# A change to a kernel

A Trainium2 kernel in Tile. Each change is traced through the code before it is run; then its result is given, and at the end why.

## The inputs

From the reference program:

~~~python
D_MODEL = 1024
BATCH = 1
SEQ = 512
DEPTH = 2
GRID_W = 64
D_GROUP = 256
N_GROUPS = 4
D_MIX = N_GROUPS * D_GROUP
HEAD_DIM = 64
CONV_A_WIDTH = 31
CONV_B_WIDTH = 3
SWA_Q_HEADS = D_GROUP // HEAD_DIM
SWA_KV_HEADS = 2
SWA_WINDOW = 128
SWA_BLOCK = 128
NA_HEADS = D_GROUP // HEAD_DIM
NA_KH_MAX = 8
NA_KW = 16
ROPE_THETA = 10000.0
EPS = 1e-6
NEG_INF = -1e30
SPLIT_SIZES = (
    D_GROUP, D_GROUP, D_GROUP,
    D_GROUP, D_GROUP, D_GROUP, D_GROUP,
    SWA_Q_HEADS * HEAD_DIM, SWA_KV_HEADS * HEAD_DIM,
    SWA_KV_HEADS * HEAD_DIM, D_GROUP,
    NA_HEADS * HEAD_DIM, NA_HEADS * HEAD_DIM,
    NA_HEADS * HEAD_DIM, D_GROUP,
)
D_IN = sum(SPLIT_SIZES)
POOL_GROUPS = 4
POOL_GROUP_DIM = D_MODEL // 16
POOL_WIDTH = POOL_GROUPS * POOL_GROUP_DIM
POOL_WINDOWS = (2, 4, 8, 16)
MLA_HEADS = 8
MLA_NOPE_DIM = D_MODEL // 16
MLA_ROPE_DIM = D_MODEL // 32
MLA_V_DIM = D_MODEL // 16
MLA_Q_RANK = 3 * D_MODEL // 8
MLA_KV_RANK = D_MODEL // 4
Q_BLOCK = 128
LRU_HEADS = 4
def setup_inputs(seed=0):
    out = dict(first_inputs(seed))
    for name, value in second_inputs(seed + 1).items():
        if name != "x":
            out[name + "_2"] = value
    return out
def setup_inputs(seed=0):
    import zlib
    import numpy as np
    out = dict(_drawn_inputs(seed))
    spreads = {}
    factors = {'conv_a_b': 4.096,
     'ln_a_g': 3.239,
     'ln_a_b': 8.0,
     'swa_sink': 8.0,
     'na_rpb': 8.0,
     'g_q_2': 8.0,
     'g_kv_2': 6.788,
     'b_lru_a_2': 48.336,
     'b_lru_x_2': 23.309,
     'b_gate_2': 8.0}
    for name, (base, spread) in spreads.items():
        noise = np.random.default_rng([zlib.crc32(name.encode()), seed]).standard_normal(out[name].shape)
        drawn = base * np.exp(spread * noise) if base else spread * noise
        out[name] = __import__('jax').numpy.asarray(drawn.astype(out[name].dtype))
    for name, factor in factors.items():
        out[name] = (out[name] * factor).astype(out[name].dtype)
    return out
~~~

## The kernel

This version passes the check below.

~~~python
from contextlib import ExitStack
import numpy as np
import concourse.bass as bass
import concourse.tile as tile
from concourse import mybir
from concourse._compat import with_exitstack
F32 = mybir.dt.float32
F32R = mybir.dt.float32r
I32 = mybir.dt.int32
AF = mybir.ActivationFunctionType
ALU = mybir.AluOpType
AX = mybir.AxisListType
PSUM = bass.MemoryType.PSUM
P = 128
S = 512
D = 1024
KD = D // P
DEPTH = 2
EPS = 1e-6
NEG = -1e30
FLOOR = -3.0e38
CH = 1024
WORK = 11
PROBS = 2
RAW, WBUF = 2, 2
AU, AV, AZ, BB, BC, BX, BZ, CQ, CK, CV, CZ, DQ, DK, DV, DZ = 0, 2, 4, 6, 8, 10, 12, 14, 16, 17, 18, 20, 22, 24, 26
SWA_ORDER = (0, 2, 1, 3)
_VECS = [
    ("norm_g", DEPTH, D), ("conv_a_b", DEPTH, 256), ("ln_a_g", DEPTH, 256), ("ln_a_b", DEPTH, 256),
    ("final_norm_g", 1, D), ("g_mix_2", DEPTH, D), ("pool_scale_2", DEPTH, 256), ("g_q_2", DEPTH, 384),
    ("g_kv_2", DEPTH, 256), ("conv_b_2", DEPTH, 256), ("b_lru_a_2", DEPTH, 256), ("b_lru_x_2", DEPTH, 256),
    ("lru_lambda_2", DEPTH, 256), ("b_gate_2", DEPTH, 3072), ("g_ffn_2", DEPTH, D), ("g_final_2", 1, D),
]
_CONVS = [("conv_a_w", DEPTH, 31), ("conv_b_w", DEPTH, 3), ("conv_w_2", DEPTH, 4)]
VCOL = {}
_n = 0
for _name, _l, _w in _VECS:
    VCOL[_name] = (_n, _w // P)
    _n += _l * _w // P
for _name, _l, _w in _CONVS:
    VCOL[_name] = (_n, 2 * _w)
    _n += _l * 2 * _w
NVEC = _n
@with_exitstack
def two_blocks(ctx: ExitStack, tc: tile.TileContext, g: dict):
    nc = tc.nc
    V, A, G, T = nc.vector, nc.scalar, nc.gpsimd, nc.tensor
    cst = ctx.enter_context(tc.tile_pool(name="cst", bufs=1))
    wp = ctx.enter_context(tc.tile_pool(name="wp", bufs=1))
    ap_ = ctx.enter_context(tc.tile_pool(name="act", bufs=1))
    ps = ctx.enter_context(tc.tile_pool(name="ps", bufs=1, space=PSUM))
    cnt = [0]
    def uniq(n):
        cnt[0] += 1
        return f"{n}_{cnt[0]}"
    def work(n="w", shape=(P, S), dt=F32):
        return ap_.tile(list(shape), dt, tag="work", name=uniq(n), bufs=WORK)
    def gate(n="g", shape=(P, S), dt=F32):
        return ap_.tile(list(shape), dt, tag="gate", name=uniq(n), bufs=16)
    def hl(n="hl", dt=F32R):
        return ap_.tile([P, S], dt, tag="hl", name=uniq(n), bufs=32)
    def small(n="s", dt=F32):
        return ap_.tile([P, 8], dt, tag="small", name=uniq(n), bufs=24)
    def mmps(n="mm"):
        return ps.tile([P, S], F32, tag="mm", name=uniq(n), bufs=3)
    def auxps(n="aux"):
        return ps.tile([P, S], F32, tag="aux", name=uniq(n), bufs=1)
    def scps(n="sc"):
        return ps.tile([P, S], F32, tag="sc", name=uniq(n), bufs=2)
    def tps(n="t"):
        return ps.tile([P, S], F32, tag="t", name=uniq(n), bufs=1)
    def ops(n="o"):
        return ps.tile([P, S], F32, tag="o", name=uniq(n), bufs=1)
    x = [ap_.tile([P, S], F32, tag=f"x{k}", name=f"x{k}", bufs=1) for k in range(KD)]
    vec = cst.tile([P, NVEC], F32, name="vec")
    nc.sync.dma_start(out=vec, in_=g["vec"])
    nc.sync.dma_start(out=x[0], in_=g["xT"][0:P, :])
    def col(name, l, c):
        o, w = VCOL[name]
        o += l * w + c
        return vec[:, o : o + 1]
    def const(name, shape, queue=nc.sync):
        t = cst.tile(list(shape), F32, name="c_" + name)
        queue.dma_start(out=t, in_=g[name])
        return t
    ones = cst.tile([P, P], F32, name="ones")
    G.memset(ones, 1.0)
    mean256 = cst.tile([P, P], F32, name="mean256")
    G.memset(mean256, 1.0 / 256)
    ident_r = cst.tile([P, P], F32R, name="ident_r")
    def split(src, hi, lo, scale=None, n=None):
        if scale is None:
            A.activation(hi, src, AF.Copy)
            V.tensor_tensor(lo, src, hi.bitcast(F32), op=ALU.subtract)
        else:
            A.activation(hi, src, AF.Copy, scale=scale)
            V.scalar_tensor_tensor(lo, src, scale, hi.bitcast(F32), op0=ALU.mult, op1=ALU.subtract)
    def split_tile(src, scale=None, n="h"):
        hi, lo = hl(n + "h"), hl(n + "l")
        split(src, hi, lo, scale)
        return hi, lo
    def weights(dram, kk, m):
        n = kk * m
        raw = wp.tile([P, CH], F32, tag="raw", name=uniq("raw"), bufs=RAW)
        nc.sync.dma_start(out=raw[:, :n], in_=dram)
        hi = wp.tile([P, CH], F32R, tag="whi", name=uniq("whi"), bufs=WBUF)
        lo = wp.tile([P, CH], F32R, tag="wlo", name=uniq("wlo"), bufs=WBUF)
        split(raw[:, :n], hi[:, :n], lo[:, :n])
        h = hi[:, :n].rearrange("p (k m) -> p k m", k=kk)
        l = lo[:, :n].rearrange("p (k m) -> p k m", k=kk)
        return h, l
    def mm3(out, terms):
        n = len(terms)
        for i, ((wh, wl), (xh, xl)) in enumerate(terms):
            T.matmul(out, lhsT=wh, rhs=xh, start=(i == 0), stop=False)
            T.matmul(out, lhsT=wh, rhs=xl, start=False, stop=False)
            T.matmul(out, lhsT=wl, rhs=xh, start=False, stop=(i == n - 1))
    def gemm(dram, xs, out=None, w=None):
        kk = len(xs)
        h, l = w or weights(dram, kk, P)
        out = mmps() if out is None else out
        mm3(out, [((h[:, k, :], l[:, k, :]), xs[k]) for k in range(kk)])
        return out
    def token_sums(parts):
        p = auxps("ss")
        for i, t in enumerate(parts):
            T.matmul(p, lhsT=ones, rhs=t, start=(i == 0), stop=(i == len(parts) - 1))
        ss, junk = small("ss"), work("pick")
        for b in range(4):
            V.tensor_tensor_reduce(out=junk[:, b * P : (b + 1) * P], in0=p[:, b * P : (b + 1) * P], in1=ident, scale=1.0,
                                   scalar=0.0, op0=ALU.mult, op1=ALU.add, accum_out=ss[:, b : b + 1])
        return ss[:, :4]
    def mean_eps(ss, n):
        v = small("v")[:, :4]
        V.tensor_scalar(v, ss, 1.0 / n, EPS, op0=ALU.mult, op1=ALU.add)
        return v
    def rsqrt(v):
        y, t = small("y")[:, :4], small("t")[:, :4]
        V.tensor_scalar(y.bitcast(I32), v.bitcast(I32), 1, None, op0=ALU.arith_shift_right)
        V.tensor_scalar(y.bitcast(I32), y.bitcast(I32), -1.0, float(0x5F3759DF), op0=ALU.mult, op1=ALU.add)
        for _ in range(3):
            V.tensor_tensor(t, y, y, op=ALU.mult)
            V.scalar_tensor_tensor(t, t, -0.5, v, op0=ALU.mult, op1=ALU.mult)
            V.scalar_tensor_tensor(y, t, 1.5, y, op0=ALU.add, op1=ALU.mult)
        return y
    def spread(y, n="rstd"):
        yh, yl = small("yh", dt=F32R)[:, :4], small("yl", dt=F32R)[:, :4]
        V.tensor_copy(yh, y)
        V.tensor_tensor(yl, y, yh.bitcast(F32), op=ALU.subtract)
        p = auxps("sp")
        for b in range(4):
            o = p[:, b * P : (b + 1) * P]
            T.matmul(o, lhsT=yh[:, b : b + 1].to_broadcast([P, P]), rhs=ident_r, start=True, stop=False)
            T.matmul(o, lhsT=yl[:, b : b + 1].to_broadcast([P, P]), rhs=ident_r, start=False, stop=True)
        r = ap_.tile([P, S], F32, tag="rstd", name=uniq(n), bufs=3)
        A.activation(r, p, AF.Copy)
        return r
    def rstd_of(parts, n):
        return spread(rsqrt(mean_eps(token_sums(parts), n)))
    class SumSq:
        def __init__(self, eng=G):
            self.acc, self.last, self.eng = None, None, eng
        def add(self, src, scale=1.0):
            sq = work("sq")
            A.activation(sq, src, AF.Square, scale=scale)
            if self.last is not None:
                if self.acc is None:
                    self.acc = self.last
                else:
                    new = work("sqa")
                    self.eng.tensor_tensor(new, self.acc, self.last, op=ALU.add)
                    self.acc = new
            self.last = sq
        def parts(self, at_once=False):
            if self.acc is None:
                return [self.last]
            if at_once:
                return [self.acc, self.last]
            new = work("sqa")
            V.tensor_tensor(new, self.acc, self.last, op=ALU.add)
            return [new]
    def transpose_into(out, in_):
        T.matmul(out, lhsT=in_, rhs=ident, is_transpose=True, start=True, stop=True)
    def rope(t, pm, cos, sin, out):
        rot = auxps("rot")
        T.matmul(rot, lhsT=pm, rhs=t, start=True, stop=True)
        a, b = work("ra"), work("rb")
        V.tensor_tensor(a, t, cos, op=ALU.mult)
        V.tensor_tensor(b, rot, sin, op=ALU.mult)
        V.tensor_tensor(out, a, b, op=ALU.add)
    class Probs:
        def __init__(self, keys):
            self.keys = keys
            self.off = [0]
            for b0, b1 in keys:
                self.off.append(self.off[-1] + (b1 - b0) * P)
        def rows(self, i):
            return self.p[:, self.off[i] : self.off[i + 1]]
        def block(self, i, b):
            o = self.off[i] + (b - self.keys[i][0]) * P
            return self.p[:, o : o + P]
        def softmax(self, score, mask_of, scale, sinks=None, norm=A):
            self.p = ap_.tile([P, 10 * P], F32, tag="prob", name=uniq("p"), bufs=PROBS)
            m, sm = small("m")[:, :4], small("sm")[:, :4]
            for i, (b0, b1) in enumerate(self.keys):
                sc = scps()
                n = (b1 - b0) * P
                score(sc[:, :n], i, b0, b1)
                V.tensor_tensor_reduce(out=self.rows(i), in0=sc[:, :n], in1=mask_of(i), scale=1.0, scalar=FLOOR,
                                       op0=ALU.add, op1=ALU.max, accum_out=m[:, i : i + 1])
                if i == 1:
                    yield
            nm = small("nm")[:, :4]
            if sinks is None:
                V.tensor_scalar(nm, m, -scale, None, op0=ALU.mult)
            else:
                V.tensor_scalar(nm, m, -scale, sinks[1], op0=ALU.mult, op1=ALU.min)
            yield
            for i in range(4):
                A.activation(self.rows(i), self.rows(i), AF.Exp, bias=nm[:, i : i + 1], scale=scale,
                             accum_out=sm[:, i : i + 1])
            if sinks is not None:
                es = small("es")[:, :4]
                A.activation(es, nm, AF.Exp, bias=sinks[0])
                V.tensor_tensor(sm, sm, es, op=ALU.add)
            rs = small("rs")[:, :4]
            V.reciprocal(rs, sm)
            for i in range(4):
                if norm is A:
                    A.activation(self.rows(i), self.rows(i), AF.Copy, scale=rs[:, i : i + 1])
                else:
                    V.tensor_scalar(self.rows(i), self.rows(i), rs[:, i : i + 1], None, op0=ALU.mult)
            yield
    def pv_blocks(pr, v, out):
        for i, (b0, b1) in enumerate(pr.keys):
            n = (b1 - b0) * P
            pt = tps()
            for b in range(b0, b1):
                transpose_into(pt[:, (b - b0) * P : (b - b0 + 1) * P], pr.block(i, b))
            pts = ap_.tile([P, S], F32, tag="pth", name=uniq("pt"), bufs=2)
            A.activation(pts[:, :n], pt[:, :n], AF.Copy)
            for b in range(b0, b1):
                T.matmul(out[:, i * P : (i + 1) * P], lhsT=v(b), rhs=pts[:, (b - b0) * P : (b - b0 + 1) * P],
                         start=(b == b0), stop=(b == b1 - 1))
            if i % 2:
                yield
    def pv_band(pr, v, out):
        for b in range(4):
            q0, q1 = max(b - 1, 0), min(b + 2, 4)
            w = (q1 - q0) * P
            pt = tps()
            for i in range(q0, q1):
                transpose_into(pt[:, (i - q0) * P : (i - q0 + 1) * P], pr.block(i, b))
            hi = ap_.tile([P, S], F32R, tag="pth", name=uniq("pth"), bufs=2)
            lo = ap_.tile([P, S], F32R, tag="ptl", name=uniq("ptl"), bufs=2)
            split(pt[:, :w], hi[:, :w], lo[:, :w])
            vv = v(b)
            seen = q1 if b in (0, 3) else b + 1
            T.matmul(out[:, q0 * P : seen * P], lhsT=vv, rhs=hi[:, : (seen - q0) * P], start=(b == 0), stop=False)
            if seen < q1:
                T.matmul(out[:, seen * P : q1 * P], lhsT=vv, rhs=hi[:, (seen - q0) * P : w], start=False, stop=False)
            T.matmul(out[:, q0 * P : q1 * P], lhsT=vv, rhs=lo[:, :w], start=False, stop=(b == 3))
            if b % 2:
                yield
    def gated(z_ps, R):
        z = work("z")
        V.tensor_tensor(z, z_ps, R, op=ALU.mult)
        t = work("tz")
        A.activation(t, z, AF.Tanh, scale=0.5)
        zz = work("zz")
        V.scalar_tensor_tensor(zz, t, 1.0, z, op0=ALU.add, op1=ALU.mult)
        return zz
    def scaled(p, R, n="e", alloc=work):
        t = alloc(n)
        V.tensor_tensor(t, p, R, op=ALU.mult)
        return t
    first_w = weights(g["w_in"][0, CQ], KD, P)
    for k in range(1, KD):
        nc.sync.dma_start(out=x[k], in_=g["xT"][k * P : (k + 1) * P, :])
    ident = const("ident", (P, P))
    sq = SumSq(V)
    xs = []
    for k in range(KD):
        xs.append(split_tile(x[k], col("norm_g", 0, k), "x"))
        sq.add(x[k])
    hvec = cst.tile([P, NVEC], F32, name="hvec")
    V.tensor_scalar(hvec, vec, 0.5, None, op0=ALU.mult)
    def hcol(name, l, c):
        o, w = VCOL[name]
        o += l * w + c
        return hvec[:, o : o + 1]
    A.activation(ident_r, ident, AF.Copy)
    R = rstd_of(sq.parts(), D)
    pm64 = const("pm64", (P, P))
    swa_mask = const("swa_mask", (P, 3 * P))
    sink = cst.tile([P, 2 * 4], F32, name="sink")
    nc.sync.dma_start(out=sink, in_=g["sink"].to_broadcast([P, 8]))
    nsink = cst.tile([P, 2 * 4], F32, name="nsink")
    V.tensor_scalar(nsink, sink, -1.0, None, op0=ALU.mult)
    pm32 = const("pm32", (P, P), nc.gpsimd)
    mla_mask = const("mla_mask", (P, 4 * P), nc.gpsimd)
    hvec = cst.tile([P, NVEC], F32, name="hvec")
    V.tensor_scalar(hvec, vec, 0.5, None, op0=ALU.mult)
    def hcol(name, l, c):
        o, w = VCOL[name]
        o += l * w + c
        return hvec[:, o : o + 1]
    A.activation(ident_r, ident, AF.Copy)
    R = rstd_of(sq.parts(), D)
    pm64 = const("pm64", (P, P))
    pm32 = const("pm32", (P, P))
    swa_mask = const("swa_mask", (P, 3 * P))
    mla_mask = const("mla_mask", (P, 4 * P))
    sink = cst.tile([P, 2 * 4], F32, name="sink")
    nc.gpsimd.dma_start(out=sink, in_=g["sink"].to_broadcast([P, 8]))
    nsink = cst.tile([P, 2 * 4], F32, name="nsink")
    V.tensor_scalar(nsink, sink, -1.0, None, op0=ALU.mult)
    class Side:
        def __init__(self, pieces):
            self.pieces, self.got = dict(pieces), {}
            self.order = [n for n, _ in pieces]
        def __getitem__(self, name):
            if name not in self.got:
                self.got[name] = self.pieces[name]()
            return self.got[name]
        def beside(self, main, steps, taps=(), per=0):
            taps = iter(taps)
            done = 0
            for n, _ in enumerate(main):
                while done < len(self.order) and done * steps <= n * len(self.order):
                    self[self.order[done]]
                    done += 1
                for _ in range(per):
                    next(taps, lambda: None)()
            for name in self.order:
                self[name]
    for l in range(DEPTH):
        cos, sin = hl("cos", F32), hl("sin", F32)
        nc.gpsimd.dma_start(out=cos, in_=g["cos64"])
        nc.gpsimd.dma_start(out=sin, in_=g["sin64"])
        def proj(c):
            return gemm(g["w_in"][l, c], xs)
        y = [None] * 8
        def finish_y(c, src):
            y[c] = split_tile(src, None, "y")
        def values(t, alloc, n):
            tp = tps()
            for b in range(4):
                transpose_into(tp[:, b * P : (b + 1) * P], t[:, b * P : (b + 1) * P])
            tp = tp.rearrange("p (b w) -> p b w", b=4)
            out = []
            for j in range(2):
                v = alloc(n)
                vv = v.rearrange("p (b w) -> p b w", b=4)
                split(tp[:, :, 64 * j : 64 * j + 64], vv[:, :, :64], vv[:, :, 64:])
                out.append(v)
            return out
        def queries(t, alloc, n):
            out = []
            for j in range(2):
                q = alloc(n)
                a, b = slice(64 * j, 64 * j + 64), slice(64 - 64 * j, 128 - 64 * j)
                split(t[a], q[a], q[b])
                out.append(q)
            return out
        def keys(t, alloc, n):
            kh = alloc(n)
            A.activation(kh, t, AF.Copy)
            out = [kh]
            for j in range(2):
                k = alloc(n)
                a, b = slice(64 * j, 64 * j + 64), slice(64 - 64 * j, 128 - 64 * j)
                V.tensor_tensor(k[a], t[a], kh[a].bitcast(F32), op=ALU.subtract)
                A.activation(k[b], t[a], AF.Copy)
                out.append(k)
            return out
        def band(i):
            return max(i - 1, 0), min(i + 2, 4)
        band_keys = [band(i) for i in range(4)]
        def scores(q, k, j):
            a = slice(64 * j, 64 * j + 64)
            def f(out, i, b0, b1):
                qi, bs = slice(i * P, (i + 1) * P), slice(b0 * P, b1 * P)
                T.matmul(out, lhsT=q[j][a, qi], rhs=k[0][a, bs], start=True, stop=False)
                T.matmul(out, lhsT=q[j][:, qi], rhs=k[1 + j][:, bs], start=False, stop=True)
            return f
        def swa_m(i):
            b0, b1 = band(i)
            return swa_mask[:, (b0 - i + 1) * P : (b1 - i + 1) * P]
        def halves(o, dst, rows):
            u = work("oh")
            A.activation(u[rows], o[64:], AF.Copy)
            V.tensor_tensor(dst[rows], o[:64], u[rows], op=ALU.add)
        def g32(n):
            return gate(n, dt=F32R)
        cq = []
        for c in range(2):
            t = scaled(gemm(g["w_in"][l, CQ + c], xs, w=first_w if l + c == 0 else None), R, "cq")
            r = work("cqr")
            rope(t, pm64, cos, sin, r)
            cq.append(queries(r, hl, "cqx"))
        t = scaled(proj(CK), R, "ck")
        r = work("ckr")
        rope(t, pm64, cos, sin, r)
        ck = keys(r, hl, "ckx")
        cv = values(scaled(proj(CV), R, "cv"), hl, "cvx")
        hc, taps = [], []
        def tap(acc, pad, c, k):
            V.scalar_tensor_tensor(acc, pad[:, k : k + S], hcol("conv_a_w", l, c * 31 + k), acc,
                                   op0=ALU.mult, op1=ALU.add)
        for c in range(2):
            v = scaled(proj(AV + c), R, "av")
            t = work("avt")
            A.activation(t, v, AF.Tanh, scale=0.5)
            u = scaled(proj(AU + c), R, "au")
            pad = ap_.tile([P, S + 30], F32, tag="pad", name=uniq("pad"), bufs=3)
            G.memset(pad[:, :15], 0.0)
            G.memset(pad[:, S + 15 :], 0.0)
            V.scalar_tensor_tensor(pad[:, 15 : S + 15], t, 1.0, u, op0=ALU.add, op1=ALU.mult)
            acc = ap_.tile([P, S], F32, tag="hc", name=uniq("hc"), bufs=2)
            V.tensor_scalar(acc, pad[:, 0:S], hcol("conv_a_w", l, c * 31), col("conv_a_b", l, c),
                            op0=ALU.mult, op1=ALU.add)
            for k in range(1, 31):
                taps.append(lambda acc=acc, pad=pad, c=c, k=k: tap(acc, pad, c, k))
            hc.append(acc)
        def swa(side):
            for c in range(2):
                ot = work("oc")
                for j in range(2):
                    h = 4 * l + SWA_ORDER[2 * c + j]
                    pr = Probs(band_keys)
                    yield from pr.softmax(scores(cq[c], ck, j), swa_m, 0.125, (sink[:, h : h + 1], nsink[:, h : h + 1]))
                    o = ops()
                    yield from pv_band(pr, lambda b: cv[j][:, b * P : (b + 1) * P], o)
                    halves(o, ot, slice(64 * j, 64 * j + 64))
                V.tensor_tensor(ot, ot, side["zc", c], op=ALU.mult)
                finish_y(4 + c, ot)
        def scaled_tiles(p, n):
            t = work(n)
            V.tensor_tensor(t.rearrange("p (j r c) -> p r j c", j=4, r=8), p.rearrange("p (r j c) -> p r j c", j=4, r=8),
                            R.rearrange("p (r j c) -> p r j c", j=4, r=8), op=ALU.mult)
            return t
        def na(side):
            for c in range(2):
                ot = work("od")
                for j in range(2):
                    mid, ends = side["bias", c][j]
                    pr = Probs(band_keys)
                    yield from pr.softmax(scores(side["dq", c], side["dk", c], j),
                                          lambda i: ends[:, :256] if i == 0 else ends[:, 256:] if i == 3 else mid[:, :384], 1.0)
                    o = ops()
                    dv = side["dv", c]
                    yield from pv_band(pr, lambda b: dv[j][:, b * P : (b + 1) * P], o)
                    halves(o, ot, slice(64 * j, 64 * j + 64))
                yt = work("yd")
                V.tensor_tensor(yt.rearrange("p (r j c) -> p r j c", j=4, r=8), ot.rearrange("p (j r c) -> p r j c", j=4, r=8),
                                side["zd", c].rearrange("p (r j c) -> p r j c", j=4, r=8), op=ALU.mult)
                finish_y(6 + c, yt)
        def biases(c):
            out = []
            for h in (2 * c, 2 * c + 1):
                mid, ends = gate("bmid"), gate("bends")
                nc.gpsimd.dma_start(out=mid[:, :384], in_=g["rpb"][l, h, :, :384])
                nc.gpsimd.dma_start(out=ends, in_=g["rpb"][l, h, :, 384:])
                out.append((mid, ends))
            return out
        def scaled_keys(c):
            t = scaled_tiles(proj(DK + c), "dkr")
            A.activation(t, t, AF.Copy, scale=0.125)
            return keys(t, g32, "dk")
        def conv_b(c):
            xb = scaled(proj(BX + c), R, "bx")
            cb = scaled(proj(BC + c), R, "bc")
            pad = ap_.tile([P, S + 30], F32, tag="pad", name=uniq("padb"), bufs=3)
            G.memset(pad[:, :1], 0.0)
            G.memset(pad[:, S + 1 : S + 2], 0.0)
            V.tensor_tensor(pad[:, 1 : S + 1], cb, xb, op=ALU.mult)
            return pad
        def gate_b(c):
            pad = side["xb", c]
            acc = work("convb")
            V.tensor_scalar(acc, pad[:, 0:S], col("conv_b_w", l, c * 3), None, op0=ALU.mult)
            for k in range(1, 3):
                V.scalar_tensor_tensor(acc, pad[:, k : k + S], col("conv_b_w", l, c * 3 + k), acc,
                                       op0=ALU.mult, op1=ALU.add)
            bg = scaled(proj(BB + c), R, "bb")
            V.tensor_tensor(bg, acc, bg, op=ALU.mult)
            return bg
        def finish_b(c):
            zz = gated(proj(BZ + c), R)
            V.tensor_tensor(zz, side["hb", c], zz, op=ALU.mult)
            finish_y(2 + c, zz)
        def layer_norm():
            for t in taps:
                t()
            mu = auxps("mu")
            for c in range(2):
                T.matmul(mu, lhsT=mean256, rhs=hc[c], start=(c == 0), stop=(c == 1))
            ssq = SumSq()
            for c in range(2):
                V.tensor_tensor(hc[c], hc[c], mu, op=ALU.subtract)
                ssq.add(hc[c])
            rl = rstd_of(ssq.parts(), 256)
            for c in range(2):
                V.tensor_tensor(hc[c], hc[c], rl, op=ALU.mult)
                t = work("lnt")
                A.activation(t, hc[c], AF.Tanh, bias=hcol("ln_a_b", l, c), scale=hcol("ln_a_g", l, c))
                V.tensor_scalar(hc[c], hc[c], hcol("ln_a_g", l, c), hcol("ln_a_b", l, c), op0=ALU.mult, op1=ALU.add)
                V.scalar_tensor_tensor(hc[c], t, 1.0, hc[c], op0=ALU.add, op1=ALU.mult)
        def finish_a(c):
            side["ln", 0]
            zz = gated(proj(AZ + c), R)
            V.tensor_tensor(zz, hc[c], zz, op=ALU.mult)
            finish_y(c, zz)
        made = {
            "zc": lambda c: gated(proj(CZ + c), R),
            "bias": biases,
            "dq": lambda c: queries(scaled_tiles(proj(DQ + c), "dq"), g32, "dq"),
            "dk": scaled_keys,
            "dv": lambda c: values(scaled_tiles(proj(DV + c), "dv"), g32, "dv"),
            "zd": lambda c: gated(proj(DZ + c), R),
            "xb": conv_b, "hb": gate_b, "yb": finish_b, "ya": finish_a, "ln": lambda c: layer_norm(),
        }
        order = ["zc0", "bias0", "dq0", "zc1", "dk0", "dv0", "xb0", "hb0", "yb0", "zd0", "bias1", "dq1", "dk1", "dv1", "ln0",
                 "xb1", "hb1", "zd1", "yb1", "ya0", "ya1"]
        side = Side([((n[:-1], int(n[-1])), lambda n=n: made[n[:-1]](int(n[-1]))) for n in order])
        taps = iter(taps)
        def attention():
            yield from swa(side)
            yield from na(side)
        side.beside(attention(), 8 * 5, taps, 2)
        sq = SumSq()
        last = l == DEPTH - 1
        sqf = SumSq() if last else None
        nxs = []
        for m in range(KD):
            p = gemm(g["w_out"][l, m], y)
            V.scalar_tensor_tensor(x[m], p, 0.5, x[m], op0=ALU.mult, op1=ALU.add)
            sq.add(x[m])
            if last:
                V.tensor_scalar(x[m], x[m], col("final_norm_g", 0, m), None, op0=ALU.mult)
                sqf.add(x[m])
                nxs.append(split_tile(x[m], col("g_mix_2", 0, m), "x"))
            else:
                nxs.append(split_tile(x[m], col("norm_g", l + 1, m), "x"))
        xs = nxs
        v1 = mean_eps(token_sums(sq.parts()), D)
        if not last:
            R = spread(rsqrt(v1))
        else:
            v2 = small("v2")[:, :4]
            V.tensor_scalar(v2, token_sums(sqf.parts()), 1.0 / D, None, op0=ALU.mult)
            V.scalar_tensor_tensor(v2, v1, EPS, v2, op0=ALU.mult, op1=ALU.add)
            R = spread(rsqrt(v2))
            R1 = spread(rsqrt(v1))
            for m in range(KD):
                V.tensor_tensor(x[m], x[m], R1, op=ALU.mult)
    o, w = VCOL["lru_lambda_2"]
    lam = vec[:, o : o + DEPTH * w]
    nl = DEPTH * w
    sp4 = cst.tile([P, nl], F32, name="sp4")
    t0, t1, t2, t3 = (cst.tile([P, nl], F32, name=f"spt{i}") for i in range(4))
    A.activation(t0, lam, AF.Abs)
    A.activation(t0, t0, AF.Exp, scale=-1.0)
    V.tensor_scalar(t1, t0, 2.0, None, op0=ALU.add)
    V.reciprocal(t1, t1)
    V.tensor_tensor(t1, t0, t1, op=ALU.mult)
    V.tensor_tensor(t2, t1, t1, op=ALU.mult)
    V.memset(t3, 1.0 / 19)
    for k in range(17, 0, -2):
        V.tensor_tensor(t3, t3, t2, op=ALU.mult)
        V.tensor_scalar(t3, t3, 1.0 / k, None, op0=ALU.add)
    V.tensor_tensor(t3, t3, t1, op=ALU.mult)
    V.tensor_scalar(t0, lam, -1.0, 0.0, op0=ALU.mult, op1=ALU.max)
    V.scalar_tensor_tensor(sp4, t3, 2.0, t0, op0=ALU.mult, op1=ALU.add)
    V.tensor_scalar(sp4, sp4, 4.0, None, op0=ALU.mult)
    invc = cst.tile([P, 2, 16], F32, name="invc")
    nc.gpsimd.dma_start(out=invc, in_=g["invc"])
    bd = {}
    for l in range(DEPTH):
        for n in ("w_pool_grp_2", "w_lru_a_2", "w_lru_x_2"):
            for c in range(2):
                if l == 0:
                    bd[n, c] = cst.tile([P, P], F32, name=f"bd_{n}_{c}")
                    G.memset(bd[n, c], 0.0)
    for l in range(DEPTH):
        for n in ("w_pool_grp_2", "w_lru_a_2", "w_lru_x_2"):
            for c in range(2):
                for j in range(2):
                    nc.gpsimd.dma_start(out=bd[n, c][64 * j : 64 * j + 64, 64 * j : 64 * j + 64], in_=g[n][l, 2 * c + j])
        def proj(c):
            return gemm(g["w_in_2"][l, c], xs)
        cos, sin = gate("cos"), gate("sin")
        nc.gpsimd.dma_start(out=cos, in_=g["cos32"])
        nc.gpsimd.dma_start(out=sin, in_=g["sin32"])
        ql, sqq = [], SumSq()
        for c in range(3):
            t = scaled(proj(2 + c), R, "ql")
            sqq.add(t)
            ql.append(split_tile(t, col("g_q_2", l, c), "q"))
        Rq = rstd_of(sqq.parts(), 384)
        kl, sqk = [], SumSq()
        for c in range(2):
            t = scaled(proj(5 + c), R, "kl")
            sqk.add(t)
            kl.append(t)
        Rk = rstd_of(sqk.parts(), 256)
        ckv = []
        for c in range(2):
            t = work("ckv")
            V.tensor_tensor(t, kl[c], Rk, op=ALU.mult)
            ckv.append(split_tile(t, col("g_kv_2", l, c), "c"))
        kr = scaled(proj(7), R, "kr")
        krr = work("krr")
        rope(kr, pm32, cos, sin, krr)
        v = []
        for tt in range(4):
            v.append(ap_.tile([P, S], F32, tag="hc", name=uniq("v"), bufs=2) if tt < 2 else hl("v", F32))
        vh, vl = weights(g["w_v"][l], 2, S)
        for tt in range(4):
            p = mmps("vps")
            mm3(p, [((ckv[k][0][:, tt * P : (tt + 1) * P], ckv[k][1][:, tt * P : (tt + 1) * P]), (vh[:, k, :], vl[:, k, :]))
                    for k in range(2)])
            A.activation(v[tt], p, AF.Copy)
        q, kt, qr = {}, {}, {}
        def qk(c):
            for j in range(2):
                q[2 * c + j], kt[2 * c + j] = gate("q"), gate("k")
            if c % 2 == 0:
                t = scaled(gemm(g["w_q"][l, 4 + c // 2], ql), Rq, "qr")
                qr[c // 2] = work("qrr")
                rope(t, pm32, cos, sin, qr[c // 2])
            for j in range(2):
                r0 = 64 * (c % 2) + 32 * j
                G.tensor_copy(q[2 * c + j][64:96], qr[c // 2][r0 : r0 + 32])
            p = gemm(g["w_q"][l, c], ql)
            for j in range(2):
                V.tensor_tensor(q[2 * c + j][0:64], p[64 * j : 64 * j + 64], Rq[64 * j : 64 * j + 64], op=ALU.mult)
            p = gemm(g["w_k"][l, c], ckv)
            for j in range(2):
                A.activation(kt[2 * c + j][0:64], p[64 * j : 64 * j + 64], AF.Copy)
                G.tensor_copy(kt[2 * c + j][64:96], krr[64:96])
        yo = []
        def mla(c):
            o = ops()
            for h in (2 * c, 2 * c + 1):
                def score(out, i, b0, b1):
                    T.matmul(out, lhsT=q[h][:96, i * P : (i + 1) * P], rhs=kt[h][:96, b0 * P : b1 * P], start=True, stop=True)
                pr = Probs([(0, i + 1) for i in range(4)])
                yield from pr.softmax(score, lambda i: mla_mask[:, (3 - i) * P :], 96 ** -0.5, norm=V)
                yield from pv_blocks(pr, lambda b: v[b][:, 64 * h : 64 * h + 64], o[64 * (h % 2) : 64 * (h % 2) + 64])
            ot = work("ot")
            A.activation(ot, o, AF.Copy)
            yo.append(split_tile(ot, None, "o"))
        ypool = {}
        def pool(c):
            pu = ap_.tile([P, S + 30], F32, tag="pad", name=uniq("padp"), bufs=3)
            G.memset(pu[:, :16], 0.0)
            V.tensor_tensor(pu[:, 16 : S + 16], proj(c), R, op=ALU.mult)
            cur = pu
            mixed = work("mixed")
            w = 1
            wins = (2, 4) if c == 0 else (8, 16)
            while w < wins[1]:
                nxt = ap_.tile([P, S + 30], F32, tag="pad", name=uniq("padd"), bufs=3)
                G.memset(nxt[:, :16], 0.0)
                V.tensor_tensor(nxt[:, 16 : S + 16], cur[:, 16 : S + 16], cur[:, 16 - w : S + 16 - w], op=ALU.add)
                cur = nxt
                w *= 2
                for j in range(2):
                    if w == wins[j]:
                        r0 = 64 * j
                        V.tensor_tensor(mixed[r0 : r0 + 64, 0:16], cur[r0 : r0 + 64, 16:32], invc[r0 : r0 + 64, c, :],
                                        op=ALU.mult)
                        V.tensor_scalar(mixed[r0 : r0 + 64, 16:], cur[r0 : r0 + 64, 32 : S + 16], 1.0 / w, None,
                                        op0=ALU.mult)
            V.tensor_tensor(mixed, mixed, pu[:, 16 : S + 16], op=ALU.subtract)
            p = auxps("pool")
            T.matmul(p, lhsT=bd["w_pool_grp_2", c], rhs=mixed, start=True, stop=True)
            t = work("yp")
            A.activation(t, p, AF.Copy, scale=col("pool_scale_2", l, c))
            ypool[c] = split_tile(t, None, "yp")
        ylru, lru = {}, {}
        def lru_in(c):
            pu = ap_.tile([P, S + 30], F32, tag="pad", name=uniq("padl"), bufs=3)
            G.memset(pu[:, :3], 0.0)
            V.tensor_tensor(pu[:, 3 : S + 3], proj(8 + c), R, op=ALU.mult)
            u = work("u")
            V.tensor_scalar(u, pu[:, 0:S], col("conv_w_2", l, c * 4), col("conv_b_2", l, c), op0=ALU.mult, op1=ALU.add)
            for k in range(1, 4):
                V.scalar_tensor_tensor(u, pu[:, k : k + S], col("conv_w_2", l, c * 4 + k), u, op0=ALU.mult, op1=ALU.add)
            p = auxps("ga")
            T.matmul(p, lhsT=bd["w_lru_a_2", c], rhs=u, start=True, stop=True)
            tr = work("tr")
            A.activation(tr, p, AF.Tanh, bias=hcol("b_lru_a_2", l, c), scale=0.5)
            p = auxps("gx")
            T.matmul(p, lhsT=bd["w_lru_x_2", c], rhs=u, start=True, stop=True)
            ti = work("ti")
            A.activation(ti, p, AF.Tanh, bias=hcol("b_lru_x_2", l, c), scale=0.5)
            V.scalar_tensor_tensor(ti, ti, 1.0, u, op0=ALU.add, op1=ALU.mult)
            V.tensor_scalar(tr, tr, 1.0, sp4[:, 2 * l + c : 2 * l + c + 1], op0=ALU.add, op1=ALU.mult)
            a = work("a")
            A.activation(a, tr, AF.Exp, scale=-1.0)
            A.activation(tr, tr, AF.Tanh)
            a2 = ap_.tile([P, S + 30], F32, tag="pad", name=uniq("a2"), bufs=3)[:, :S]
            A.activation(a2, a, AF.Square)
            V.scalar_tensor_tensor(a2, a2, 1.0, tr, op0=ALU.add, op1=ALU.mult)
            lru[c] = (a, a2, ti)
        def lru_scan():
            for c in range(2):
                a2 = lru[c][1]
                A.activation(a2, a2, AF.Sqrt, scale=0.25)
            for c in range(2):
                a, a2, ti = lru[c]
                V.tensor_tensor(ti, ti, a2, op=ALU.mult)
                V.tensor_tensor_scan(a2, a, ti, 0.0, op0=ALU.mult, op1=ALU.add)
                ylru[c] = split_tile(a2, None, "yl")
        tg1 = {}
        def gate_of(i, m, alloc):
            lg = scaled(proj(10 + 8 * i + m), R, "lg")
            t = alloc("tg")
            A.activation(t, lg, AF.Tanh, bias=hcol("b_gate_2", l, 8 * i + m), scale=0.5)
            return t
        def early_gate(m):
            tg1[m] = gate_of(1, m, gate)
        def heads():
            qk(0)
            yield
            qk(1)
            yield
            for c in range(4):
                for i, _ in enumerate(mla(c)):
                    yield
                    if i == 4 and c < 2:
                        qk(c + 2)
                        yield
        pieces = [(("pool", 0), lambda: pool(0)), (("pool", 1), lambda: pool(1)), (("lru", 0), lambda: lru_in(0)),
                  (("lru", 1), lambda: lru_in(1)), (("scan", 0), lru_scan)]
        pieces += [(("gate", m), lambda m=m: early_gate(m)) for m in range(KD)]
        Side(pieces).beside(heads(), 44)
        mg = []
        for m in range(KD):
            tg = {0: gate_of(0, m, work), 2: gate_of(2, m, work), 1: tg1[m]}
            h, lo = weights(g["w_br"][l, m], 8, P)
            acc = None
            for i, k0, ops_ in ((0, 0, ypool), (2, 6, ylru), (1, 2, yo)):
                p = mmps("br")
                mm3(p, [((h[:, k0 + k, :], lo[:, k0 + k, :]), ops_[k]) for k in range(len(ops_))])
                t = work("mgt")
                V.scalar_tensor_tensor(t, tg[i], 1.0, p, op0=ALU.add, op1=ALU.mult)
                if acc is None:
                    acc = t
                else:
                    V.tensor_tensor(acc, acc, t, op=ALU.add)
            hi, lo = gate("mh", dt=F32R), gate("ml", dt=F32R)
            split(acc, hi, lo)
            mg.append((hi, lo))
        sq = SumSq()
        hs = []
        for m in range(KD):
            p = gemm(g["w_out_2"][l, m], mg)
            V.scalar_tensor_tensor(x[m], p, 0.5, x[m], op0=ALU.mult, op1=ALU.add)
            sq.add(x[m])
            hs.append(split_tile(x[m], col("g_ffn_2", l, m), "h"))
        rf = rsqrt(mean_eps(token_sums(sq.parts()), D))
        V.tensor_tensor(rf, rf, rf, op=ALU.mult)
        Rf2 = spread(rf)
        sq = SumSq()
        nxs = []
        last = l == DEPTH - 1
        for qt in range(4):
            f = []
            for c in range(8):
                p = gemm(g["w_ff1_2"][l, 8 * qt + c], hs)
                t = work("relu")
                A.activation(t, p, AF.Relu)
                V.tensor_tensor(t, t, t, op=ALU.mult)
                hi, lo = gate("fh", dt=F32R), gate("fl", dt=F32R)
                split(t, hi, lo)
                f.append((hi, lo))
            for m in range(KD):
                p = gemm(g["w_ff2_2"][l, qt, m], f)
                t = work("ff")
                V.tensor_tensor(t, p, Rf2, op=ALU.mult)
                V.tensor_tensor(x[m], x[m], t, op=ALU.add)
                if qt == 3:
                    sq.add(x[m])
                    if last:
                        A.activation(x[m], x[m], AF.Copy, scale=col("g_final_2", 0, m))
                    else:
                        nxs.append(split_tile(x[m], col("g_mix_2", l + 1, m), "x"))
        xs = nxs
        R = rstd_of(sq.parts(l == DEPTH - 1), D)
    for m in range(KD):
        ot = work("out")
        (G if m % 4 == 1 else V).tensor_tensor(ot, x[m], R, op=ALU.mult)
        nc.sync.dma_start(out=g["out"][m * P : (m + 1) * P, :], in_=ot)
def _tiled(w, cols=None):
    n, k, e = w.shape
    return w.reshape(n, k // P, P, e // P, P).transpose(0, 3, 2, 1, 4)
def _rope_tables(half, copies):
    pos = np.arange(S, dtype=np.float32)
    d = 2 * half
    inv = (10000.0 ** (-np.arange(0, d, 2, dtype=np.float32).astype(np.float64) / d)).astype(np.float32)
    ang = (pos[:, None] * inv[None, :]).astype(np.float32).astype(np.float64)
    c, s = np.cos(ang).astype(np.float32).T, np.sin(ang).astype(np.float32).T
    return np.tile(c, (2 * copies, 1)), np.tile(s, (2 * copies, 1))
def _rotation(half):
    m = np.zeros((P, P), np.float32)
    for b in range(0, P, 2 * half):
        for i in range(half):
            m[b + half + i, b + i] = -1.0
            m[b + i, b + half + i] = 1.0
    return m
def _constants():
    out = {"ident": np.eye(P, dtype=np.float32), "pm64": _rotation(32), "pm32": _rotation(16)}
    out["cos64"], out["sin64"] = _rope_tables(32, 2)
    out["cos32"], out["sin32"] = _rope_tables(16, 4)
    q, k = np.arange(P)[:, None], np.arange(3 * P)[None, :] - P
    out["swa_mask"] = np.where(np.abs(k - q) <= 128, 0.0, NEG).astype(np.float32)
    k = np.arange(4 * P)[None, :] - 3 * P
    out["mla_mask"] = np.where(k <= q, 0.0, NEG).astype(np.float32)
    t = np.arange(16, dtype=np.float32) + 1
    inv = np.empty((P, 2, 16), np.float32)
    for i, w in enumerate((2, 4, 8, 16)):
        inv[64 * (i % 2) : 64 * (i % 2) + 64, i // 2] = (1.0 / np.minimum(t, w)).astype(np.float32)
    out["invc"] = inv
    return out
def _pack(a):
    cols = []
    for name, l, w in _VECS:
        cols.append(a[name].reshape(l * w // P, P).T)
    for name, l, w in _CONVS:
        cols.append(a[name].reshape(l, w, 2, P).transpose(3, 0, 2, 1).reshape(P, l * 2 * w))
    return np.concatenate(cols, axis=1)
def _layout(a):
    d = {"xT": a["x"][0].T, "vec": _pack(a)}
    heads = [64 * h + i for h in SWA_ORDER for i in range(64)]
    cols = np.arange(3584)
    cols[1792:2048] = 1792 + np.array(heads)
    cols[2304:2560] = 2304 + np.array(heads)
    d["w_in"] = _tiled(a["w_in"][:, :, cols])
    rows = np.arange(D)
    rows[512:768] = 512 + np.array(heads)
    d["w_out"] = _tiled(a["w_out"][:, rows, :])
    d["sink"] = a["swa_sink"].reshape(1, 8)
    pad = np.concatenate([a["na_rpb"], np.full((DEPTH, 4, 15, 1), NEG, np.float32)], axis=3)
    qr, qc = np.arange(P)[:, None] // 16, np.arange(P)[:, None] % 16
    rows, cols = [], []
    for j, tiles in ((1, (0, 1, 2)), (0, (0, 1)), (3, (2, 3))):
        key = np.concatenate([np.arange(P) + P * t for t in tiles])[None, :]
        kr, kc = key % P // 16, 16 * (key // P) + key % 16
        c0 = np.clip(16 * j + qc - 8, 0, 48)
        ok = (kc >= c0) & (kc < c0 + 16)
        rows.append(np.broadcast_to(kr - qr + 7, ok.shape))
        cols.append(np.where(ok, np.clip(kc - 16 * j - qc, -15, 15) + 15, 31))
    d["rpb"] = pad[:, :, np.concatenate(rows, axis=1), np.concatenate(cols, axis=1)]
    w = a["w_in_2"]
    d["w_in_2"] = _tiled(np.concatenate([w[..., :896], w[..., 896:928], w[..., 896:928], w[..., 896:928], w[..., 896:928],
                                         w[..., 928:]], axis=2))
    wq = a["w_q_up_2"].reshape(DEPTH, 384, 8, 96)
    d["w_q"] = _tiled(np.concatenate([wq[..., :64].reshape(DEPTH, 384, 512), wq[..., 64:].reshape(DEPTH, 384, 256)], axis=2))
    wk = a["w_kv_up_2"].reshape(DEPTH, 256, 8, 128)
    d["w_k"] = _tiled(wk[..., :64].reshape(DEPTH, 256, 512))
    d["w_v"] = wk[..., 64:].reshape(DEPTH, 2, P, 512).transpose(0, 2, 1, 3)
    d["w_br"] = _tiled(np.concatenate([a["w_pool_proj_2"], a["w_mla_o_2"], a["w_lru_proj_2"]], axis=1))
    d["w_out_2"] = _tiled(a["w_out_2"])
    d["w_ff1_2"] = _tiled(a["w_ff1_2"])
    d["w_ff2_2"] = a["w_ff2_2"].reshape(DEPTH, 4, 8, P, 8, P).transpose(0, 1, 4, 3, 2, 5)
    for n in ("w_pool_grp_2", "w_lru_a_2", "w_lru_x_2"):
        d[n] = a[n]
    d.update(_constants())
    return {n: np.ascontiguousarray(v) for n, v in d.items()}
def kernel(**inputs):
    import concourse.bacc as bacc
    from concourse.bass_utils import run_bass_kernel_spmd
    arrays = _layout({n: np.asarray(v) for n, v in inputs.items()})
    nc = bacc.Bacc("TRN2", target_bir_lowering=False, num_devices=1)
    g = {}
    for n, v in arrays.items():
        g[n] = nc.dram_tensor("in_" + n, v.shape, mybir.dt.from_np(v.dtype), kind="ExternalInput").ap()
    g["out"] = nc.dram_tensor("outT", (D, S), F32, kind="ExternalOutput").ap()
    with tile.TileContext(nc) as tc:
        two_blocks(tc, g)
    r = run_bass_kernel_spmd(nc, [{"in_" + n: v for n, v in arrays.items()}], core_ids=[0])
    return np.ascontiguousarray(r.results[0]["outT"].T)[None]
~~~

## The check

Each version is built for the chip and then run in the instruction-level simulator with its race detector on. The run must end, and the outputs must be finite and agree with the reference within bounds. A version can fail by a data race, a semaphore race, a deadlock, NaN or inf, wrong values, a read of memory that it has not written, or a refusal by the build. The simulator fills memory that was never written with NaN and refuses most reads of bytes that still belong to an earlier tile. Tile gives a tile its slot at its first write; tiles of one tag take their slots in the order in which the code first writes them, while other ready work may be reordered; a deadlock over slots is found when the kernel is built.

## Change 1, to the kernel above

~~~diff
--- before.py
+++ after.py
@@ -593,35 +593,33 @@
         cos, sin = gate("cos"), gate("sin")
         nc.gpsimd.dma_start(out=cos, in_=g["cos32"])
         nc.gpsimd.dma_start(out=sin, in_=g["sin32"])
+        kl, sqk = [], SumSq()
+        for c in range(2):
+            t = scaled(proj(5 + c), R, "kl")
+            sqk.add(t)
+            kl.append(t)
+        Rk = rstd_of(sqk.parts(), 256)
         ql, sqq = [], SumSq()
         for c in range(3):
             t = scaled(proj(2 + c), R, "ql")
             sqq.add(t)
             ql.append(split_tile(t, col("g_q_2", l, c), "q"))
         Rq = rstd_of(sqq.parts(), 384)
-        kl, sqk = [], SumSq()
-        for c in range(2):
-            t = scaled(proj(5 + c), R, "kl")
-            sqk.add(t)
-            kl.append(t)
-        Rk = rstd_of(sqk.parts(), 256)
         ckv = []
         for c in range(2):
-            t = work("ckv")
-            V.tensor_tensor(t, kl[c], Rk, op=ALU.mult)
-            ckv.append(split_tile(t, col("g_kv_2", l, c), "c"))
+            V.tensor_tensor(kl[c], kl[c], Rk, op=ALU.mult)
+            ckv.append(split_tile(kl[c], col("g_kv_2", l, c), "c"))
         kr = scaled(proj(7), R, "kr")
         krr = work("krr")
         rope(kr, pm32, cos, sin, krr)
-        v = []
-        for tt in range(4):
-            v.append(ap_.tile([P, S], F32, tag="hc", name=uniq("v"), bufs=2) if tt < 2 else hl("v", F32))
-        vh, vl = weights(g["w_v"][l], 2, S)
-        for tt in range(4):
-            p = mmps("vps")
-            mm3(p, [((ckv[k][0][:, tt * P : (tt + 1) * P], ckv[k][1][:, tt * P : (tt + 1) * P]), (vh[:, k, :], vl[:, k, :]))
-                    for k in range(2)])
-            A.activation(v[tt], p, AF.Copy)
+        v = [ap_.tile([P, S], F32, tag="hc", name=uniq("v"), bufs=2) if tt < 2 else hl("v", F32) for tt in range(4)]
+        def values():
+            vh, vl = weights(g["w_v"][l], 2, S)
+            for tt in range(4):
+                ts = slice(tt * P, (tt + 1) * P)
+                p = mmps("vps")
+                mm3(p, [((ckv[k][0][:, ts], ckv[k][1][:, ts]), (vh[:, k, :], vl[:, k, :])) for k in range(2)])
+                A.activation(v[tt], p, AF.Copy)
         q, kt, qr = {}, {}, {}
         def qk(c):
             for j in range(2):
@@ -723,21 +721,23 @@
             return t
         def early_gate(m):
             tg1[m] = gate_of(1, m, gate)
+        pieces = [(("pool", c), lambda c=c: pool(c)) for c in range(2)] + [(("lru", c), lambda c=c: lru_in(c)) for c in range(2)]
+        pieces += [(("scan", 0), lru_scan)]
+        pieces += [(("gate", m), lambda m=m: early_gate(m)) for m in range(KD)]
+        side = Side(pieces)
         def heads():
-            qk(0)
-            yield
-            qk(1)
-            yield
             for c in range(4):
                 for i, _ in enumerate(mla(c)):
                     yield
                     if i == 4 and c < 2:
                         qk(c + 2)
                         yield
-        pieces = [(("pool", 0), lambda: pool(0)), (("pool", 1), lambda: pool(1)), (("lru", 0), lambda: lru_in(0)),
-                  (("lru", 1), lambda: lru_in(1)), (("scan", 0), lru_scan)]
-        pieces += [(("gate", m), lambda m=m: early_gate(m)) for m in range(KD)]
-        Side(pieces).beside(heads(), 44)
+        side["pool", 0]
+        values()
+        qk(0)
+        side["pool", 1]
+        qk(1)
+        side.beside(heads(), 42)
         mg = []
         for m in range(KD):
             tg = {0: gate_of(0, m, work), 2: gate_of(2, m, work), 1: tg1[m]}
~~~

### Trace

1. Hunks in order.
 (a) The `kl`/`sqk`/`Rk` block moves before the `ql`/`Rq` block. It touches tags work (11), mm (3), aux (1), small, rstd (3) and the weight buffers.
 (b) `ckv` now scales `kl[c]` in place instead of writing a new work tile.
 (c) `v` becomes a list comprehension with the same tags (hc 2, hl), and its filling moves into `values()`.
 (d) `pieces` and `side = Side(pieces)` move above `heads()`, which loses two yields.
 (e) The order becomes `side["pool", 0]`, `values()`, `qk(0)`, `side["pool", 1]`, `qk(1)`, `side.beside(heads(), 42)`.

2. In-place scaling. Could `V.tensor_tensor(kl[c], kl[c], Rk, op=ALU.mult)` spoil a value still needed? The other reader of `kl[c]` is `sqk.add(t)`, a Square on ScalarE. `Rk` depends on that square through `sqk.parts()`, `token_sums` and `spread`, so the multiply follows it by data, and Tile also records the write after read. The split then reads the scaled tile. Input and output are the same elements at the same addresses, so no shifted overlap exists. The product equals the old `ckv`, and no later line reads `kl`.

3. rstd tag, 3 slots. In layer 0 of block 2, `R` and `R1` were written last. `Rk` takes the older R's slot, which is free once block 1's last layer has used it. `Rq` takes the slot of `R1`, which only needs the eight `x[m]` multiplies. In layer 1 the live set is `R`, `Rk`, `Rq`, three in all. `Rf2` later reuses `Rk`'s slot, whose last readers are the two `kl` multiplies. The count never needs a fourth live tile.

4. Work tag around the move. `kl[0]` and `kl[1]` now live across the ql loop. The ql loop writes t, sq, t, sq, t, sqa, sq in some close order, then sqa and junk. Each `t` dies after its square and split, and each `sq` after its sum. Do two held tiles starve it? Nine slots remain, and the whole ql block writes nine or so short-lived tiles, none waiting on a later one. The `kl` tiles themselves wait on `Rk`, whose work tiles (sqa, junk) come before ql's, and on their own splits, whose hl tiles come behind ql's. No cycle arises.

5. Names. `side` is a local of `two_blocks`, rebound here. Block 1's closures `gate_b`, `finish_b`, `finish_a` and `attention` that read it have all run. `values` likewise rebinds block 1's three-argument `values`, whose last callers are block 1's `cv` and `"dv"`. The lambdas bind `c=c` and `m=m`. `pool`, `lru_in`, `lru_scan` and `early_gate` are defined before `pieces`, and `values()` is called after `ckv` and `v` are bound.

6. Does `beside` run the pool pieces twice? `__getitem__` tests `if name not in self.got`; the stored None still counts as present. `self[self.order[0]]` at n=0 and index 1 at n=4 only advance `done`.

7. Who writes `v` before it is read? `values()` runs once, before `qk(0)`, and fills all four tiles. The first reader is `pv_blocks` in `mla(0)`. hc has two slots; both are written in tt=0 and 1, and layer 1 reuses them after layer 0's `mla(3)`. Similarly `q`, `kt`, `qr[0]` for heads 0 to 3 come from `qk(0)` and `qk(1)` before `heads()` starts.

8. Pool inputs. `pool(0)` reads `bd["w_pool_grp_2", 0]` and `invc`, both loaded earlier in the program text, and `R` and `xs`. Pad tag, 3 slots: c=0 writes pu and two nxt, c=1 writes pu and four nxt, with pu, cur and nxt live at most. `ypool[c]` is filled before the merge.

9. hl tag, 32 slots. Writing order: xs 16, ql 6 (22), ckv 4 (26), ypool[0] 2 (28), v[2..3] 2 (30), ypool[1] 2 (32). Nothing has been waited on yet, and `values()`, `qk(0)` and `qk(1)` are all reachable. The next is `yo[0]`, making 34. Which release serves it? ql and ckv are last read in `qk(3)`, later in the code, so the question is whether `qk(3)` can go ahead.

10. Yields: each head gives 3 from softmax and 2 from `pv_blocks`. `mla(0)` has n=0..4, `qk(2)`, n=5, n=6..10. `mla(1)` has n=11..15, `qk(3)`, n=16, n=17..21. `mla(2)` is 22..31 and `mla(3)` 32..41, 42 in all, matching `steps`. Piece i runs when 42·i <= 13·n: lru 0 at n=7, lru 1 at n=10, scan at n=13, first gate at n=17, last (i=12) at n=39.

11. Between `yo[0]`'s split (after n=10) and `qk(3)` (after n=15) come half of `mla(1)` and the scan. The scan's splits also queue on hl (38), behind `yo[0]`. `qk(3)` has c odd, so it takes no work or hl tile: only gate q/k, mm and weight slots, plus reads of `qr[1]` and `krr`. No earlier mm or weight user is held by hl; lru 1's gemm feeds a pad tile. The removed steps put the first gate after `qk(3)`, so less stands ahead of it than before. Other ready work may pass the waiting splits, so `qk(3)` proceeds and frees ten slots, enough for `yo[0]` and `ylru`.

12. Gate tag, 16 slots: cos, sin, then 4 per qk: 6, 10, 14 after `qk(2)`. `qk(3)` would make 18, but cos and sin end with `qk(2)`'s rope and heads 0 and 1 end with `mla(0)`, whose output is copied out through `ot` without hl. Sixteen or fewer remain. Early gates follow as more heads finish.

13. Work tag while hl waits: krr, qr[1], a and ti for two c, and `ot` make seven. In lru 1 itself: krr, qr[1], a0, ti0, u, tr, ti, a make eight. Below eleven. Pads held by the scan's waiting splits are two of three, and no pad is written after lru 1 in this layer.

14. PSUM. aux has one slot; `pool`, `rot`, ga and gx each copy or consume it before the next. `values` uses mm with `start` on the first matmul of each bank, as `mm3` sets. No operand gains a new shape or engine; `ckv[k][0][:, ts]` is the old slice.

15. Forecast: the riskiest new arrangement is the hl queue, full at 32 before `mla(0)` ends. It is closed by `qk(3)` needing no hl or work slot and depending on none of the waiting splits. The in-place `kl` write is closed by its data dependence through `Rk`. Nothing followed leads to a failure, so the version is expected to pass.

Verdict before the run: it passes the check (chance of passing: 88 in 100).

### Result

The version passed the check.

## Why change 1 passed

A near version deadlocked:

~~~text
DeadlockException: Deadlock detected!
Tile padd_1271_5588 (needed by I-5589, InstMemset from kernel.py::664) is waiting for a slot of tag 'pad' of pool 'act' (bufs=3); all of that tag's slots are held by a2_1233_5446, padd_1270_5585, padp_1264_5550.
Tile mm_1320_5744 (needed by I-5745, InstMatmult from kernel.py::115) is waiting for a slot of tag 'mm' of pool 'ps' (bufs=3); all of that tag's slots are held by mm_1285_5620, mm_1294_5648, mm_1298_5666.
Tile raw_1384_5986 (needed by I-5987, InstDMACopy from kernel.py::105) is waiting for a slot of tag 'raw' of pool 'wp' (bufs=2); all of that tag's slots are held by raw_1361_5895, raw_1370_5921.
[cut]
~~~

From that version to this one:

~~~diff
--- before.py
+++ after.py
@@ -736,5 +736,5 @@
         values()
         qk(0)
-        side["lru", 0]
+        side["pool", 1]
         qk(1)
         side.beside(heads(), 42)
~~~

The tightest point is tag `pad`, with three slots. In `pool(1)`, `pu` stays live until `V.tensor_tensor(mixed, mixed, pu[:, 16 : S + 16], op=ALU.subtract)`, and from the second of its four doublings on `cur` and `nxt` are two further tiles, so it needs all three slots. `lru_in` leaves `a2` in a `pad` slot until `lru_scan`.

The line `side["pool", 1]` before `qk(1)` finishes both pools before any `a2` exists. After it, `lru_in(1)` needs at most the first `a2`, its own `pu` and its own `a2`: three.

The near version has `side["lru", 0]` there, so `pool(1)` runs later inside `beside`. The message names the holders: `a2_1233_5446`, `padp_1264_5550` (the `pu`) and `padd_1270_5585` (the first `nxt`). The second, `padd_1271_5588`, waits at its memset. `a2` is freed only after the scan's `split_tile(a2, None, "yl")`, whose `hl` tiles come in written order behind those of `ypool[1]`, which `pool(1)` has yet to make: a cycle. The waits on `mm` and `raw` are likely consequences. The slot counts come from the code. That tiles of a tag take slots in written order is the stated rule of the check.

On a chip. No chip run of this version is shown, and a pass in the simulator leaves that open.

The trace in hindsight. The forecast was right. 

Step 8 counts `pu`, `cur` and `nxt` as three pads, and step 13 counts two pads held by the scan. Neither joins the two: an `a2` alive during `pool(1)` would make four. Step 15 names the hl queue instead as the riskiest arrangement.

That hl count also stops early. After 38 − 10 = 28, `yo[1]` and `yo[2]` bring it to 32, and `yo[3]` fits only because `v[2]` and `v[3]` are free after the last head, giving 32 again. The pass settles that hl doubt, and also those over the in-place `kl` and the gate and work tags.

To carry over. When pieces that share a tag are reordered, add the tiles an earlier piece leaves alive for a later consumer to the next piece's own peak, and compare the sum with `bufs`. Here `a2` waits for the scan and `pool(1)` alone needs all three `pad` slots.
